# A change to a kernel

A Trainium2 kernel in raw Bass. Each change is traced through the code before it is run; then its result is given, and at the end why.

## The inputs

From the reference program:

~~~python
D_MODEL = 1024
BATCH = 1
SEQ = 1024
DEPTH = 1
DEC_BATCH = 1
DEC_SEQ = 64
PAST_LEN = 256
CHUNK = 64
W_MIX = 512
N_BRANCH = 3
POOL_WINDOWS = (2, 4, 8, 16)
POOL_GROUPS = len(POOL_WINDOWS)
POOL_GROUP_W = W_MIX // POOL_GROUPS
POOL_HIST = max(POOL_WINDOWS) - 1
SSM_GROUP_CH = 16
SSM_GROUPS = W_MIX // SSM_GROUP_CH
SSM_STATE = 64
DT_MIN = 1e-3
DT_MAX = 1e-1
FOX_HEADS = 8
FOX_HEAD_DIM = W_MIX // FOX_HEADS
Q_BLOCK = 128
FORGET_BIAS_INIT = 2.0
NEG_INF = -1e30
D_FF = 2816
CONV_W = 3
EPS = 1e-6
COL_POOL = 0
COL_SSM = W_MIX
COL_Q = 2 * W_MIX
COL_K = 3 * W_MIX
COL_V = 4 * W_MIX
COL_F = 5 * W_MIX
COL_GATE = 5 * W_MIX + FOX_HEADS
D_IN = COL_GATE + N_BRANCH * D_MODEL
kernel_name = "hybrid_pool_s5_fox_streaming_step"
~~~

The reference program's inputs, by name, type and shape:

~~~text
x_prompt: float32 [1, 1024, 1024]
x_sample: float32 [1, 64, 1024]
cache_pool: float32 [1, 1, 15, 512]
state_ssm_re: float32 [1, 1, 32, 64]
state_ssm_im: float32 [1, 1, 32, 64]
cache_k: float32 [1, 1, 256, 8, 64]
cache_v: float32 [1, 1, 256, 8, 64]
cache_logf: float32 [1, 1, 256, 8]
cache_ffn_conv: float32 [1, 1, 2, 5632]
norm_mix_g: float32 [1, 1024]
w_in: float32 [1, 1024, 5640]
b_f: float32 [1, 8]
w_pool: float32 [1, 4, 128, 128]
pool_scale: float32 [1, 512]
lam_re: float32 [1, 32, 64]
lam_im: float32 [1, 32, 64]
log_dt: float32 [1, 32]
b_re: float32 [1, 32, 64, 16]
b_im: float32 [1, 32, 64, 16]
c_re: float32 [1, 32, 16, 64]
c_im: float32 [1, 32, 16, 64]
d_skip: float32 [1, 512]
w_glu: float32 [1, 512, 512]
b_glu: float32 [1, 512]
w_branch: float32 [1, 3, 512, 1024]
w_out: float32 [1, 1024, 1024]
norm_ffn_g: float32 [1, 1024]
w_up: float32 [1, 1024, 5632]
conv_w: float32 [1, 3, 5632]
conv_b: float32 [1, 5632]
w_down: float32 [1, 2816, 1024]
norm_final_g: float32 [1024]
~~~

## The kernel

This version passes the check below. Parts that the changes do not touch are left out, as marked.

~~~python
from contextlib import ExitStack
import math
import concourse.bass as bass
from concourse import mybir
F32, F32R = mybir.dt.float32, mybir.dt.float32r
ALU, ACT, AX = mybir.AluOpType, mybir.ActivationFunctionType, mybir.AxisListType
P = 128
D = 1024
TP, TS, PAST = 1024, 64, 256
T = TP + TS
TK = T + PAST
KD = D // P
W = 512
MW = W // P
HEADS, HD = 8, 64
# ... lines 16 to 29 left out
    def __init__(self, sem, names, loop=False):
        self.sem, self.names, self.loop, self.n = sem, list(names), loop, 0
# ... lines 32 to 57 left out
def split_weights(pool, n_pairs, buf, s, first=0):
    if not first:
        pool.sem_inc(s.w_split, 2)
    with pool.Fori(first, n_pairs) as i:
        for a in range(2):
            pool.wait_ge(s.raw_ld[a], 16 * i + 16)
            pool.wait_ge(s.mm_done, 2 * i + (a + 1))
            pool.sem_inc(buf.pool_tick, 1)
            split_tile(pool, buf, s, a, 2 * i + a)
def prefetch_blocks(eng, m, nxt, sources, own=None, own_blocks=0):
    if own:
        eng.wait_ge(own.w_split, own_blocks + 2)
    for a, (src, shape) in enumerate(sources):
        eng.dma_start(shape(m.raw[:, a]), src).then_inc(nxt.raw_ld[a], 16)
def prefetch_split(pool, m, nxt, own=None, own_matmuls=0, gain=None):
    pool.sem_inc(nxt.w_split, 2)
    if own:
        pool.wait_ge(own.mm_done, own_matmuls + 2)
    for a in range(2):
        pool.wait_ge(nxt.raw_ld[a], 16)
        split_tile(pool, m, nxt, a, a, gain)
def whole(raw):
    return raw
def two_tiles(raw):
    return raw.rearrange("p (k o) c -> p k (o c)", k=MW)
class WeightSems:
    def __init__(self, sem, tag):
        self.raw_ld = [sem(f"{tag}_raw_ld{a}") for a in range(2)]
        self.w_split, self.w_hi, self.mm_done = sem(f"{tag}_w_split"), sem(f"{tag}_w_hi"), sem(f"{tag}_mm_done")
        self.w_scaled = sem(f"{tag}_w_scaled")
def three_pass(pe, out, lhs, rhs, cols, first=True, last=True, ks=range(KD)):
    (wh, wl), (xh, xl) = lhs, rhs
    c0, cn = cols
    ks = list(ks)
    for k in ks:
        for n, (w, x) in enumerate(((wh, xh), (wh, xl), (wl, xh))):
# ... lines 94 to 96 left out
class NormSems:
    def __init__(self, sem, tag):
        (self.sq_ready, self.sq_used, self.sum_done, self.root_done, self.inv_done, self.nt_ready, self.hi_ready,
         self.lo_ready) = (sem(f"{tag}_{n}") for n in ("sq_ready", "sq_used", "sum_done", "root_done", "inv_done",
                                                      "nt_ready", "hi_ready", "lo_ready"))
class NormBuffers:
    def __init__(self, sq, acc, inv, nt, ss):
        self.sq, self.acc, self.inv, self.nt, self.ss = sq, acc, inv, nt, ss
# ... lines 105 to 107 left out
def norm_scalar(act, m, b, s, split=True, squares=True):
# ... lines 109 to 112 left out
    for g, (c0, cn) in enumerate(GROUPS):
        act.wait_ge(s.sum_done, g + 1)
        act.activation(b.inv[:, c0:c0 + cn], b.ss[:, g, 0:cn], ACT.Sqrt, scale=1.0 / D,
                       bias=m.eps[:, 0:1]).then_inc(s.root_done, 1)
# ... lines 117 to 121 left out
    for g, (c0, cn) in enumerate(GROUPS):
        pe.matmul(b.ss[:, g, 0:cn], m.ones[:], b.acc[:, c0:c0 + cn], start=True, stop=True).then_inc(s.sum_done, 1)
def norm_vector(dve, m, b, s, gain, split=True, squares=True):
# ... lines 125 to 129 left out
    for g, (c0, cn) in enumerate(GROUPS):
        dve.wait_ge(s.root_done, g + 1)
        dve.reciprocal(b.inv[:, c0:c0 + cn], b.inv[:, c0:c0 + cn]).then_inc(s.inv_done, 1)
    dve.wait_ge(s.inv_done, len(GROUPS))
    if not split:
        for c0, c1 in ((0, TP // 2), (TP // 2, T)):
            for k in range(KD):
                x = m.xt[:, k, c0:c1]
                dve.scalar_tensor_tensor(out=x, in0=x, scalar=gain[:, k:k + 1], in1=b.inv[:, c0:c1],
                                         op0=ALU.mult, op1=ALU.mult).then_inc(s.nt_ready, 1)
        return
    def low(k):
        dve.wait_ge(s.hi_ready, k + 1)
        dve.wait_ge(s.nt_ready, k + 1)
        dve.tensor_tensor(m.hl[:, k], b.nt[:, k % 2], m.hh[:, k].bitcast(F32), ALU.subtract).then_inc(s.lo_ready, 1)
    for k in range(KD):
        if k >= 2:
            dve.wait_ge(s.lo_ready, k - 1)
        dve.scalar_tensor_tensor(out=b.nt[:, k % 2], in0=m.xt[:, k], scalar=gain[:, k:k + 1], in1=b.inv[:],
                                 op0=ALU.mult, op1=ALU.mult).then_inc(s.nt_ready, 1)
        if k:
            low(k - 1)
    low(KD - 1)
# ... lines 153 to 155 left out
class SsmTables:
# ... lines 157 to 189 left out
    def tensor_lam(self, pe, m):
        pe.wait_ge(self.lam_ld, 96)
        for n in range(3):
            mm = pe.transpose(self.lam_ps[:, n * G32:(n + 1) * G32], self.lam_rows[:, n], m.ident[0:G32, 0:G32])
        mm.then_inc(self.lam_turned, 1)
    def tensor_c(self, pe, m):
        pe.wait_ge(self.c_ld, 64)
        pe.wait_ge(self.lam_out, 1)
        for n, out in enumerate((self.cx_ps, self.cy_ps)):
            for k in range(MW):
                mm = pe.transpose(out[:, k * P:(k + 1) * P], self.c_rows[:, n, k], m.ident[:])
        mm.then_inc(self.c_turned, 1)
    def scalar_exp_dt(self, act):
        lre, lim, dt, fr, fi, den, ea, turn, c1, s1, t1, t2, t3 = self.small
        act.wait_ge(self.dt_ld, 16)
        act.activation(dt[:], dt[:], ACT.Exp).then_inc(*self.act_did.mark("exp_dt"))
    def scalar_exp(self, act):
        lre, lim, dt, fr, fi, den, ea, turn, c1, s1, t1, t2, t3 = self.small
        act.wait_ge(self.re_dt_ready, 1)
        act.activation(ea[:], t1[:], ACT.Exp).then_inc(*self.act_did.mark("exp_re"))
        act.activation(self.tab[:, :, R16], t1[:], ACT.Exp, scale=float(C)).then_inc(*self.act_did.mark("exp_chunk"))
# ... lines 211 to 234 left out
    def double(self, dve, re, im, n, k0, k):
# ... lines 236 to 242 left out
        dve.tensor_tensor(re[:, :, n + 1 + k0:n + 1 + k0 + k], p[0], p[1], ALU.subtract)
# ... lines 244 to 274 left out
    def vector_factors(self, dve):
# ... lines 276 to 297 left out
        self.tt(dve, fi[:], fi[:], t2[:], ALU.subtract)
# ... lines 299 to 304 left out
    def vector_square(self, dve, times):
        lre, lim, dt, fr, fi, den, ea, turn, c1, s1, t1, t2, t3 = self.small
        for _ in range(times):
# ... lines 308 to 310 left out
            self.tt(dve, c1[:], t1[:], t2[:], ALU.subtract)
# ... lines 312 to 334 left out
    def vector_b(self, dve):
# ... lines 336 to 342 left out
        self.tt(dve, q[2], self.by[:], f[0], ALU.mult)
        self.tt(dve, q[3], self.bx[:], f[1], ALU.mult)
        self.tt(dve, self.tab[:, :, B1:B1 + SC], q[0], q[1], ALU.add)
        self.tt(dve, self.tab[:, :, B2:B2 + SC], q[2], q[3], ALU.subtract)
        dve.sem_inc(self.tab_ready, 1)
    def vector_c(self, dve):
        dve.wait_ge(self.c_turned, 1)
        by_group = lambda x: x.rearrange("p (g c) -> p g c", c=SC)
        self.step(dve, dve.tensor_copy(self.tab[0:SS, :, C1:C1 + SC], by_group(self.cx_ps[0:SS])))
        self.ts(dve, self.tab[SS:P, :, C1:C1 + SC], by_group(self.cx_ps[SS:P]), -1.0, ALU.mult)
        self.ts(dve, self.tab[:, :, C2:C2 + SC], by_group(self.cy_ps[:]), -1.0, ALU.mult)
        dve.sem_inc(self.c_out, 1)
UNITS = 9
def stage_attention(nc, m, io):
    with ExitStack() as ctx:
        sb = lambda n, s, d=F32: ctx.enter_context(nc.sbuf_tensor(n, s, d))
        ps = lambda n, s: ctx.enter_context(nc.psum_tensor(n, s, F32))
        sem = StageSems(nc)
        ctx.callback(sem.close)
        GATES, N = GATES_ATT, HEADS * UNITS
        qs = sb("qs", [P, 2, T], F32R)
        kh, kl = sb("kh", [P, 2, TK], F32R), sb("kl", [P, 2, TK], F32R)
        vhl = sb("vhl", [P, 2, 11, 2 * HD], F32R)
        nck = sb("nck", [P, 2, TK])
        prob = sb("prob", [P, 3, TP])
        pth_z, ptl_z = (sb(n, [P, P + 2 * 8 * 256], F32R) for n in ("pt_hi", "pt_lo"))
        pth, ptl = (x[:, P:].rearrange("p (s b c) -> p s b c", s=2, c=256) for x in (pth_z, ptl_z))
# ... lines 370 to 391 stand in the diff
        for t in range(TAIL_PIECES):
            piece_of[N + t] = 3 * GATES - TAIL_PIECES + t
        group_of = {}
# ... lines 395 to 402 stand in the diff
            banks = (nk + 511) // 512
            return banks, nk // banks
        def key_blocks(u):
            if u < 8:
# ... lines 407 to 417 stand in the diff
        w = gate_columns(io)
        block = ctx.enter_context(nc.Block())
        @block.sync
        def _(sp):
            for h in range(HEADS):
                j, rows = h % 2, slice(h * HD, (h + 1) * HD)
                if h >= 2:
                    sp.wait_ge(score_done, UNITS * (h - 1))
                for half, src in ((0, m.qh_d), (1, m.ql_d)):
                    sp.dma_start(qs[HD * half:HD * half + HD, j].bitcast(F32), src[rows, :]).then_inc(q_ld[j], 16)
                for half in range(2):
                    for dst, src in ((kh, m.kh_d), (kl, m.kl_d)):
                        sp.dma_start(dst[HD * half:HD * half + HD, j].bitcast(F32), src[rows, :]).then_inc(k_ld[j], 16)
                if h >= 2:
                    sp.wait_ge(top_done, UNITS * (h - 1))
                sp.dma_start(nck[:, j], m.nc_d[h:h + 1, :].partition_broadcast(P)).then_inc(nck_ld[j], 16)
                if h >= 2:
                    sp.wait_ge(pv_done, 5 * (h - 1))
                for half, src in ((0, m.vh_d), (1, m.vl_d)):
                    dst = vhl[:, :, :, half * HD:(half + 1) * HD].bitcast(F32)
                    by_tile = lambda r0, r1: src[r0:r1, rows].rearrange("(k p) d -> p k d", p=P)
                    sp.dma_start(dst[:, j, 0:8], by_tile(0, TP)).then_inc(v_ld[j], 16)
                    sp.dma_start(dst[0:TS, j, 8], src[TP:T, rows]).then_inc(v_ld[j], 16)
                    sp.dma_start(dst[:, j, 9:11], by_tile(T, TK)).then_inc(v_ld[j], 16)
                for t in range(2 + (GATES * h + 7) // HEADS, 2 + (GATES * (h + 1) + 7) // HEADS):
                    sp.wait_ge(ws.w_split, t + 1)
# ... lines 444 to 488 stand in the diff
                if part != 1:
                    if g == 0:
                        pe.wait_ge(ws.w_split, t + 3)
                    if p:
                        pe.wait_ge(gate_raw, p)
                ks = range(KD) if part is None else range(part * KD // 2, (part + 1) * KD // 2)
                mm = three_pass(pe, gp[:, 0:GROUPS[g][1]], (lambda k: m.wh[:, t % 2, k], lambda k: m.wl[:, t % 2, k]),
                                (lambda k: m.hh[:, k], lambda k: m.hl[:, k]), GROUPS[g], first=part != 1, last=part != 0, ks=ks)
                if part != 0:
                    mm.then_inc(ws.mm_done if g == 2 else gate_mm, 1)
            def turn(n):
                nq = extent(n)[0]
# ... lines 501 to 513 stand in the diff
                blocks = key_blocks(2 * q + 1 if q < 4 else 8)
                def turned(part, part_z, b, cn):
                    if q == 4 or b < len(blocks) - 1:
                        return part[0:cn, g % 2, b, 0:nq]
# ... lines 518 to 531 stand in the diff
            score(1)
            for n in range(N + 2):
                if n in group_of:
                    pv(group_of[n])
                if n in half_of:
                    gate_piece(*half_of[n])
                elif n in piece_of:
                    gate_piece(piece_of[n])
                if n + 2 < N:
                    score(n + 2)
                if n < N:
                    turn(n)
        @block.scalar
        def _(act):
            for a in range(2):
                act.sem_inc(o_st[a], 32)
# ... lines 548 to 555 stand in the diff
                act.wait_ge(gate_raw, p + 1)
                act.activation(gout[:, c0:c0 + cn], gout[:, c0:c0 + cn], ACT.Tanh, scale=0.5).then_inc(gate_out, 1)
            def gate_store(p):
                t, g = divmod(p, 3)
                c0, cn = GROUPS[g]
# ... lines 561 to 567 stand in the diff
                if u < 8:
                    nb = len(blocks)
                    ins = act.activation(pth[:, slot, 0:nb, c0:c0 + P],
                                         pp[:, n % 2, 0:nb * P].rearrange("p (b c) -> p b c", c=P), ACT.Copy)
                else:
                    for b, (_, cn, _) in enumerate(blocks):
                        ins = act.activation(pth[0:cn, slot, b, 0:TS], pp[0:cn, n % 2, b * P:b * P + TS], ACT.Copy)
                ins.then_inc(p_hi, 1)
            def out_high(g):
                nq = group(g)[2]
                act.wait_ge(o_sum_done, g + 1)
                act.wait_ge(o_st[g % 2], 32 * (g // 2) + 32)
                act.activation(oh[:, g % 2, 0:nq], o_sum[:, g % 2, 0:nq], ACT.Copy).then_inc(o_hi, 1)
            def out_part(g):
                nq = group(g)[2]
                act.wait_ge(pv_done, g + 1)
                if g:
                    act.wait_ge(o_sum_done, g)
                act.activation(o_part[:, 0:nq], op[HD:P, 0:nq], ACT.Copy).then_inc(o_part_done, 1)
            def out_store(g):
                h, q, nq, _ = group(g)
                act.wait_ge(o_lo, g + 1)
                for dst, src in ((m.yh_d, oh), (m.yl_d, ol)):
                    act.dma_start(dst[2, h * HD:(h + 1) * HD, 256 * q:256 * q + nq],
                                  src[:, g % 2, 0:nq].bitcast(F32)).then_inc(o_st[g % 2], 16)
            for p in range(HEAD_PIECES):
                gate(p)
                gate_store(p)
            exp(0)
            for n in range(N + 3):
                if 1 <= n <= N:
                    prob_high(n - 1)
                if n in group_of:
                    out_part(group_of[n])
                if n + 1 < N:
                    exp(n + 1)
                if n in group_of:
                    out_high(group_of[n])
                if n in piece_of:
                    gate(piece_of[n])
                    gate_store(piece_of[n])
                if n - 1 in group_of:
                    out_store(group_of[n - 1])
        @block.vector
# ... lines 612 to 621 stand in the diff
                banks, cn = score_banks(n)
                by_bank = lambda t: t.rearrange("p (b c) -> p b c", b=banks)
# ... lines 624 to 633 stand in the diff
                dve.wait_ge(exp_done, n + 1)
                dve.reciprocal(inv[0:nq, x:x + 1], total[0:nq, x:x + 1]).then_inc(inv_done, 1)
                dve.wait_ge(inv_done, n + 1)
                dve.tensor_scalar(prob[0:nq, x, 0:nk], prob[0:nq, x, 0:nk], inv[0:nq, x:x + 1], None,
                                  ALU.mult).then_inc(norm_done, 1)
            def out_low(g):
                nq = group(g)[2]
                dve.wait_ge(o_hi, g + 1)
                dve.wait_ge(o_sum_done, g + 1)
                dve.tensor_tensor(ol[:, g % 2, 0:nq], o_sum[:, g % 2, 0:nq], oh[:, g % 2, 0:nq].bitcast(F32),
                                  ALU.subtract).then_inc(o_lo, 1)
            def out_sum(g):
                nq = group(g)[2]
                dve.wait_ge(o_part_done, g + 1)
                if g >= 2:
# ... lines 649 to 655 stand in the diff
                if u < 8:
                    nb = len(blocks)
                    ins = dve.tensor_tensor(ptl[:, slot, 0:nb, c0:c0 + P],
                                            pp[:, n % 2, 0:nb * P].rearrange("p (b c) -> p b c", c=P),
                                            pth[:, slot, 0:nb, c0:c0 + P].bitcast(F32), ALU.subtract)
                else:
                    for b, (_, cn, _) in enumerate(blocks):
                        ins = dve.tensor_tensor(ptl[0:cn, slot, b, 0:TS], pp[0:cn, n % 2, b * P:b * P + TS],
                                                pth[0:cn, slot, b, 0:TS].bitcast(F32), ALU.subtract)
                ins.then_inc(p_lo, 1)
            def gate_scale(p):
                t, g = divmod(p, 3)
                c0, cn = GROUPS[g]
                dve.wait_ge(*((ws.mm_done, t + 3) if g == 2 else (gate_mm, pieces_before(p) + 1)))
                if t:
                    dve.wait_ge(g_st[g], 16 * t)
                dve.tensor_tensor(gout[:, c0:c0 + cn], gp[:, 0:cn], m.inv_b[:, c0:c0 + cn], ALU.mult).then_inc(gate_raw, 1)
            for p in range(HEAD_PIECES):
                gate_scale(p)
            row_max(0)
            row_max(1)
            for n in range(N + 3):
                if n < N:
                    normalise(n)
                if n - 1 in group_of:
                    out_low(group_of[n - 1])
                if 1 <= n <= N:
# ... lines 683 to 685 left out
                if n in piece_of:
                    gate_scale(piece_of[n])
                if n + 2 < N:
                    row_max(n + 2)
def split_tile(pool, m, s, a, n, gain=None):
    if gain is not None:
        pool.tensor_tensor(m.raw[:, a], m.raw[:, a], gain, ALU.mult).then_inc(s.w_scaled, 1)
        pool.wait_ge(s.w_scaled, n + 1)
    pool.tensor_copy(m.wh[:, a], m.raw[:, a]).then_inc(s.w_hi, 1)
    pool.wait_ge(s.w_hi, n + 1)
    pool.tensor_tensor(m.wl[:, a], m.raw[:, a], m.wh[:, a].bitcast(F32), ALU.subtract).then_inc(s.w_split, 1)
def by_channel(gain):
    return gain.unsqueeze(2).to_broadcast([P, KD, P])
# ... lines 699 to 703 left out
def stage_entry(nc, m, io):
    with ExitStack() as ctx:
        sb = lambda n, s, d=F32: ctx.enter_context(nc.sbuf_tensor(n, s, d))
        ps = lambda n, s: ctx.enter_context(nc.psum_tensor(n, s, F32))
        sem = StageSems(nc)
        ctx.callback(sem.close)
        U0, S0 = HIST, HIST + TP + HIST
        UP = S0 + TS
# ... lines 712 to 761 left out
        const, sq_done, root_done, invc_done, diag_done, bc_done, inv_done = (
            sem(n) for n in ("const_done", "sq_done", "root_done", "invc_done", "diag_done", "bc_done", "inv_done"))
        x_turned, x_out, x_hi, x_lo, vec_done, vec_out = (
            sem(n) for n in ("x_turned", "x_out", "x_hi", "x_lo", "vec_done", "vec_out"))
        w_scaled, w_hi, w_split, tile_mm, f_mm, mix_mm, evac = (
            sem(n) for n in ("w_scaled", "w_hi", "w_split", "tile_mm", "f_mm", "mix_mm", "evac"))
# ... lines 768 to 799 left out
        def _(sp):
# ... lines 801 to 804 left out
            def load_w(t):
                sp.wait_ge(w_split, t - 1)
                sp.dma_start(m.raw[:, t % 2], columns(t)).then_inc(w_ld[t % 2], 16)
# ... lines 808 to 836 left out
            def store_tokens(job):
# ... lines 838 to 841 left out
                if kind == "v":
                    outs += [((m.vh_d[0:TP], m.vh_d[TP:T]), tokh, tok_hi, n + 1, toklh_st[a]),
                             ((m.vl_d[0:TP], m.vl_d[TP:T]), tokl, tok_lo, n + 1, toklh_st[a])]
                for (dst_p, dst_s), src, done, count, st in outs:
# ... lines 846 to 848 left out
                    sp.dma_start(dst_s[:, cols], src[0:TS, a, 8]).then_inc(st, 16)
# ... lines 850 to 857 left out
            for i, job in enumerate(JOBS):
# ... lines 859 to 871 left out
                if job == ("v", 0):
                    sp.wait_ge(f_sums, 2)
                    for c0, c1, s0 in ((0, TP, 0), (TP, T, TP + PAST), (T, TK, TP)):
                        sp.dma_start(m.nc_d[:, c0:c1], fq[:, s0:s0 + c1 - c0]).then_inc(nc_st, 16)
                if job == ("v", 2):
                    sp.wait_ge(f_out, 1)
                    sp.dma_start(io["logf_p"][0, 0].rearrange("(j p) h -> p j h", p=P), fout[:, 0:8]).then_inc(fout_st, 16)
                    sp.dma_start(io["logf_s"][0, 0], fout[0:TS, 8]).then_inc(fout_st, 16)
# ... lines 880 to 889 left out
            for a in range(2):
                sp.wait_ge(w_split, len(TILES) - 1 + a)
                sp.dma_start(m.raw[:, a], gates[:, :, a * P:(a + 1) * P]).then_inc(m.gate_ws.raw_ld[a], 16)
# ... lines 893 to 910 left out
        def _(pool):
            pool.memset(m.ident[:], 0.0).then_inc(const, 1)
# ... lines 913 to 916 left out
            pool.affine_select(out=m.ident[:], in_=m.ident[:], compare_op=ALU.not_equal, fill=1.0, base=0,
                               pattern=[[-1, P]], channel_multiplier=1).then_inc(const, 1)
            pool.wait_ge(g_out, 1)
            gain = by_channel(m.gain1[:])
            for t in range(len(TILES)):
                a = t % 2
                pool.wait_ge(w_ld[a], 16 * (t // 2) + 16)
                pool.tensor_tensor(m.raw[:, a], m.raw[:, a], gain, ALU.mult).then_inc(w_scaled, 1)
                if t >= 2:
                    pool.wait_ge(tile_mm, t - 1)
                pool.wait_ge(w_scaled, t + 1)
                pool.tensor_copy(m.wh[:, a], m.raw[:, a]).then_inc(w_hi, 1)
                pool.wait_ge(w_hi, t + 1)
                pool.tensor_tensor(m.wl[:, a], m.raw[:, a], m.wh[:, a].bitcast(F32), ALU.subtract).then_inc(w_split, 1)
            pool.sem_inc(m.gate_ws.w_split, 2)
            pool.wait_ge(m.gate_ws.raw_ld[0], 16)
            pool.wait_ge(tile_mm, len(TILES) - 1)
            split_tile(pool, m, m.gate_ws, 0, 0, gain)
        @block.tensor
        def _(pe):
            pe.wait_ge(const, 5)
            pe.wait_ge(g_ld, 16)
            pe.transpose(acc[0][:, 0, 0:KD], grow[:], m.ident[0:KD, 0:KD]).then_inc(g_turned, 1)
            def turn_x(j):
# ... lines 941 to 944 left out
                for k in range(KD):
                    mm = pe.transpose(by_k[j % 2][:, k, 0:cn], xtok[0:cn, j % 4, k * P:(k + 1) * P], m.ident[0:cn, 0:cn])
                mm.then_inc(x_turned, 1)
            def group(i, t, g):
                a, b = i % 2, t % 2
                return three_pass(pe, acc[a][:, g, 0:GROUPS[g][1]], (lambda k: m.wh[:, b, k], lambda k: m.wl[:, b, k]),
                                  (lambda k: m.hh[:, k], lambda k: m.hl[:, k]), GROUPS[g])
            def turn_z(job, part):
# ... lines 953 to 958 left out
                for n in range(n0, n1):
                    c0, cn = TOK[n]
                    mm = pe.transpose(tr[0:cn, b, (n - n0) * P:(n - n0 + 1) * P], z[:, z_of[job] % 2, c0:c0 + cn], m.ident[:])
# ... lines 962 to 972 left out
            pe.wait_ge(w_split, 1)
# ... lines 974 to 986 left out
            for i, job in enumerate(JOBS):
# ... lines 988 to 993 left out
                else:
                    pe.wait_ge(inv_done, 3)
# ... lines 996 to 1008 left out
                else:
                    t = tile_of[job]
                    pe.wait_ge(w_split, t + 1)
# ... lines 1012 to 1063 left out
        def _(act):
            act.dma_start(grow[:], io["norm_mix_g"][0].rearrange("(k p) -> k p", p=P)).then_inc(g_ld, 16)
            for t in range(2):
                act.dma_start(m.raw[:, t], columns(t)).then_inc(w_ld[t], 16)
            act.wait_ge(const, 5)
            for j, (c0, cn) in enumerate(TOK):
# ... lines 1070 to 1072 left out
                act.activation(junk[0:cn], xtok[0:cn, j % 4], ACT.Square, accum_out=ss[0:cn, j:j + 1]).then_inc(sq_done, 1)
# ... lines 1074 to 1076 left out
            act.activation(root, ss, ACT.Sqrt, scale=1.0 / D, bias=m.eps[:, 0:1]).then_inc(root_done, 1)
# ... lines 1078 to 1081 left out
            for g, (c0, cn) in enumerate(GROUPS):
                act.activation(m.inv_b[:, c0:c0 + cn], acc[1][:, g, 0:cn], ACT.Copy).then_inc(inv_done, 1)
            def high(job):
                p = z_of[job]
                act.wait_ge(evac, JOBS.index(job) + 1)
                if p >= 2:
                    act.wait_ge(qk_st[p % 2], 32 * (p // 2))
                act.activation(zh[:, p % 2], z[:, p % 2], ACT.Copy).then_inc(part_hi, 1)
            def tokens_high(job):
# ... lines 1091 to 1098 left out
                act.activation(tokh[0:TS, n % 2, 8], tok[0:TS, x % 2, 8], ACT.Copy).then_inc(tok_hi, 1)
# ... lines 1100 to 1118 left out
            act.activation(fe[:, 0:T], fe[:, 0:T], ACT.Exp).then_inc(f_exp, 1)
            act.wait_ge(f_exp, 1)
            act.activation(fe[:, 0:T], fe[:, 0:T], ACT.Ln, bias=m.ones[0:HEADS, 0:1]).then_inc(f_exp, 1)
# ... lines 1122 to 1146 left out
        def _(dve):
# ... lines 1148 to 1155 left out
            dve.tensor_copy(m.gain1[:], acc[0][:, 0, 0:KD]).then_inc(g_out, 1)
            for j, (c0, cn) in enumerate(TOK):
                x, hi = xr[:, :, c0:c0 + cn], m.hh[:, :, c0:c0 + cn]
                dve.wait_ge(x_out, j + 1)
                dve.tensor_copy(hi, x).then_inc(x_hi, 1)
                dve.wait_ge(x_hi, j + 1)
                dve.tensor_tensor(m.hl[:, :, c0:c0 + cn], x, hi.bitcast(F32), ALU.subtract).then_inc(x_lo, 1)
# ... lines 1163 to 1165 left out
            for j, (c0, cn) in enumerate(TOK):
                dve.tensor_scalar(diag[:, c0:c0 + cn], m.ident[:, 0:cn], invc[:, j:j + 1], None, ALU.mult).then_inc(diag_done, 1)
            dve.wait_ge(inv_done, 3)
# ... lines 1169 to 1199 left out
            def low(job):
                p = z_of[job]
                dve.wait_ge(part_hi, p + 1)
                dve.tensor_tensor(zl[:, p % 2], z[:, p % 2], zh[:, p % 2].bitcast(F32), ALU.subtract).then_inc(part_lo, 1)
# ... lines 1204 to 1220 left out
            def tokens_low(job):
# ... lines 1222 to 1224 left out
                dve.tensor_tensor(tokl[0:TS, n % 2, 8], tok[0:TS, x % 2, 8], tokh[0:TS, n % 2, 8].bitcast(F32),
                                  ALU.subtract).then_inc(tok_lo, 1)
# ... lines 1227 to 1231 left out
            def windows(g):
# ... lines 1233 to 1235 left out
                for k in range(g + 1):
                    lo, h = 2 ** (k + 1) - 1, 2 ** k
# ... lines 1238 to 1245 left out
                dve.tensor_tensor(d[:, 0:C], d[:, 0:C], up[:, U0:U0 + C], ALU.subtract).then_inc(d_done, 1)
            def pooled_low(g):
                dve.wait_ge(d_hi, g + 1)
                dve.tensor_tensor(dl, pool_d[g], dh.bitcast(F32), ALU.subtract).then_inc(d_lo, 1)
# ... lines 1250 to 1266 left out
            dve.tensor_tensor(wf[:], wf[:], m.gain1[:].unsqueeze(2).to_broadcast([P, KD, HEADS]), ALU.mult).then_inc(wf_scaled, 1)
# ... lines 1268 to 1272 left out
            dve.tensor_tensor(wfl[:], wf[:], wfh[:].bitcast(F32), ALU.subtract).then_inc(wf_lo, 1)
# ... lines 1274 to 1282 left out
            dve.tensor_tensor(cvl, cv, cvh.bitcast(F32), ALU.subtract).then_inc(cv_lo, 1)
# ... lines 1284 to 1304 left out
            dve.tensor_copy(fn[:, TP:TP + PAST], clfn).then_inc(f_step, 1)
            dve.wait_ge(f_step, 4)
            dve.wait_ge(f_exp, 2)
            dve.tensor_tensor(fn[:, 0:TP], fe[:, 0:TP], fq[:, 0:TP], ALU.subtract).then_inc(f_step, 1)
            dve.tensor_tensor(fn[:, TP + PAST:TK], fe[:, TP:T], fq[:, TP:T], ALU.subtract).then_inc(f_step, 1)
# ... lines 1310 to 1323 left out
            dve.tensor_scalar(fout[0:TS, 8], tr[0:TS, 1, 8 * HEADS:9 * HEADS], -1.0, None, ALU.mult).then_inc(f_out, 1)
# ... lines 1325 to 1336 left out
            dve.tensor_tensor(wpl[:], wp[:], wph[:].bitcast(F32), ALU.subtract).then_inc(wp_lo, 1)
# ... lines 1338 to 1364 left out
GATES_ATT = 11
# ... lines 1366 to 1368 left out
def mix_engines(nc, m, io, sems):
    ps, sem = m.bank, lambda n: sems(f"mix_{n}")
# ... lines 1371 to 1374 left out
    with ExitStack() as outer:
        y = outer.enter_context(nc.sbuf_tensor("y", [P, MW, T], F32))
        with ExitStack() as inner:
            sb = lambda n, s, d=F32: inner.enter_context(nc.sbuf_tensor(n, s, d))
# ... lines 1379 to 1389 left out
        with ExitStack() as inner:
            sb = lambda n, s, d=F32: inner.enter_context(nc.sbuf_tensor(n, s, d))
# ... lines 1392 to 1403 left out
    tm_ld, fin_st, consts, fin_mm, fin_out = (sem(n) for n in ("tm_ld", "fin_st", "consts", "fin_mm", "fin_out"))
    g_st, g_ld = [sem(f"gate_st{g}") for g in range(3)], [sem("g_ld0"), sem("g_ld1")]
    piece_mm, gate_raw, gate_out = (sem(n) for n in ("piece_mm", "gate_raw", "gate_out"))
    b2_ld, even_mm, prod_done, sum_done, hi, lo = (sem(n) for n in (
        "b2_ld", "even_mm", "prod_done", "sum_done", "hi", "lo"))
    ws, gws = m.merge_ws, m.gate_ws
# ... lines 1410 to 1436 left out
    def sync(sp):
# ... lines 1438 to 1443 left out
        def load_gate(n):
            sp.wait_ge(gws.w_split, n + 1)
            sp.dma_start(m.raw[:, n % 2], gate_w[:, :, n * P:(n + 1) * P]).then_inc(gws.raw_ld[n % 2], 16)
        def load_glu(a):
            sp.wait_ge(gws.w_split, 24 + a + 1)
            sp.dma_start(two_tiles(m.raw[:, a]),
                         column_blocks(io["w_glu"][0], MW)[:, :, 2 * a * P:2 * (a + 1) * P]).then_inc(ws.raw_ld[a], 16)
        def load_branch(n, i):
            a = i % 2
            sp.wait_ge(ws.w_split, 2 + 4 * ORDER.index(n) + i + 1)
            sp.dma_start(two_tiles(m.raw[:, a]), column_blocks(io["w_branch"][0, n], MW)[:, :, 2 * i * P:2 * (i + 1) * P]
                         ).then_inc(ws.raw_ld[a], 16)
        def toeplitz(t):
            sp.wait_ge(*act_did.at(f"kp{t}"))
            sp.wait_ge(*dve_did.at(f"kp{t}"))
            if t == 0:
                sp.wait_ge(consts, 2)
# ... lines 1461 to 1488 left out
        sp.wait_ge(ws.mm_done, 4)
# ... lines 1490 to 1502 left out
        for a in range(2):
            if a:
                sp.wait_ge(lo, MW)
                sp.dma_start(m.xt[:, MW:KD], m.xt_d[:, MW:KD]).then_inc(m.x_ld[1], 16)
            sp.wait_ge(ws.w_split, 12 + a + 3)
            sp.dma_start(m.raw[:, a], w_out[:, :, a * P:(a + 1) * P]).then_inc(m.out_ws.raw_ld[a], 16)
        sp.wait_ge(fin_st, 64)
    def gpsimd(pool):
# ... lines 1511 to 1527 left out
        def gate_split(n):
            pool.wait_ge(gws.raw_ld[n % 2], 16 * (n // 2) + 16)
# ... lines 1530 to 1544 left out
        pool.sem_inc(ws.w_split, 2)
        for a in range(2):
            pool.wait_ge(ws.raw_ld[a], 16)
            pool.wait_ge(piece_mm, tiles_done(22 + a - GATE0))
            split_tile(pool, m, ws, a, a)
        split_weights(pool, 7, m, ws, first=1)
        pool.sem_inc(m.out_ws.w_split, 2)
        for a in range(2):
            pool.wait_ge(m.out_ws.raw_ld[a], 16)
            pool.wait_ge(ws.mm_done, 12 + a + 3)
            split_tile(pool, m, m.out_ws, a, a)
    def tensor(pe):
        pe.sem_inc(ws.mm_done, 2)
        def gate_pieces(t, slot):
            for p in pieces(t, slot):
                n, g = GATE0 + p // 3, p % 3
                if g == 0:
                    pe.wait_ge(gws.w_split, n + 3)
# ... lines 1563 to 1575 left out
        pe.wait_ge(consts, 2)
        for t in tiles:
# ... lines 1578 to 1635 left out
            if t == MW - 1:
                pe.wait_ge(ws.w_split, 3)
# ... lines 1638 to 1652 left out
        part(0, 1, operand["glu"], [3]).then_inc(ws.mm_done, 1)
        pe.wait_ge(ws.w_split, 4)
        for c in range(2):
            pe.wait_ge(*act_did.at(f"sig{c}"))
            part(1, c, operand["glu"], tiles).then_inc(ws.mm_done if c else even_mm, 1)
# ... lines 1658 to 1660 left out
        for ph, n in enumerate(ORDER):
# ... lines 1662 to 1667 left out
            for d in range(KD):
                a, c = d // 2 % 2, d % 2
                if c == 0:
                    pe.wait_ge(ws.w_split, 2 + 4 * ph + d // 2 + 3)
# ... lines 1672 to 1675 left out
                part(a, c, operand[n], tiles).then_inc(ws.mm_done if c else even_mm, 1)
    def scalar(act):
        def gate_pieces(t, slot):
            for p in pieces(t, slot):
                n, (c0, cn) = GATE0 + p // 3, GROUPS[p % 3]
                act.wait_ge(gate_raw, p + 1)
                act.activation(gout[:, c0:c0 + cn], gout[:, c0:c0 + cn], ACT.Tanh, scale=0.5).then_inc(gate_out, 1)
# ... lines 1683 to 1743 left out
        for o in tiles:
            act.wait_ge(*((ws.mm_done, o // 2 + 3) if o % 2 else (even_mm, o // 2 + 1)))
            if o >= 2:
                act.wait_ge(*dve_did.at(f"r{o - 2}"))
            for g, (c0, cn) in enumerate(GROUPS):
                ins = act.activation(sig[:, o % 2, c0:c0 + cn], acc[o % 2][:, g, 0:cn], ACT.Sigmoid,
                                     bias=m.vec[:, 32 + o:33 + o])
# ... lines 1751 to 1758 left out
        for ph in (1, 2):
            for d in range(KD):
                gate_load(ph, d)
                if ph == 2 and d % 2:
                    for e in (d - 1, d):
                        act.wait_ge(sum_done, 17 + e)
                        act.activation(hh[:, e * T:(e + 1) * T], merged[:, e * T:(e + 1) * T], ACT.Copy,
                                       scale=0.5).then_inc(hi, 1)
    def vector(dve):
# ... lines 1768 to 1775 left out
        def y_low(k):
            dve.wait_ge(*act_did.at(f"gelu_hi{k}_3"))
            dve.tensor_tensor(m.hl[:, k], y[:, k], m.hh[:, k].bitcast(F32), ALU.subtract).then_inc(
# ... lines 1779 to 1789 left out
        dve.memset(d0[:, :, 0:1], 0.0).then_inc(consts, 2)
        dve.wait_ge(consts, 2)
        gate_pieces(0, "start")
        for t in tiles:
# ... lines 1794 to 1834 left out
            dve.tensor_tensor(x1[:], x1[:], x2[:], ALU.subtract).then_inc(*mark("d1"))
# ... lines 1836 to 1881 left out
        for o in tiles:
            dve.wait_ge(*act_did.at(f"r_hi{o}"))
            dve.tensor_tensor(yl[:, o], y[:, o], yh[:, o].bitcast(F32), ALU.subtract).then_inc(*dve_did.mark(f"r_lo{o}"))
        def gated(ph, d):
            c, at = d % 2, 8 * ph + d
            dve.wait_ge(g_ld[c], 16 * (at // 2) + 16)
            dve.wait_ge(*((ws.mm_done, 2 + 4 * ph + d // 2 + 3) if c else (even_mm, 2 + 4 * ph + d // 2 + 1)))
# ... lines 1889 to 1914 left out
def out_engines(nc, m, io, sems, ctx):
    sb = lambda n, s, d=F32: ctx.enter_context(nc.sbuf_tensor(n, s, d))
    sem = lambda n: sems(f"out_{n}")
# ... lines 1918 to 1928 left out
    inv = sb("n2_inv", [P, T])
# ... lines 1930 to 1937 left out
    raw_ld, zeroed, last_turned, last_out, st, final_mm, final_add = (
# ... lines 1939 to 1942 left out
    turned, ssq_done, final_root, final_inv = (sem(n) for n in ("turned", "ssq_done", "final_root", "final_inv"))
# ... lines 1944 to 1950 left out
    blocks = ("g0", "v0", "down0", "down1", "g1", "v1")
# ... lines 1952 to 1993 left out
        for j, (c0, cn) in enumerate(TOK):
# ... lines 1995 to 2001 left out
    def gpsimd(pool):
# ... lines 2003 to 2005 left out
        def split(i, n, blk, ld):
            hi, lo = (dwh, dwl) if blk[0] == "d" else (m.wh, m.wl)
# ... lines 2008 to 2181 left out
    def scalar(act):
# ... lines 2183 to 2188 left out
        def high(k):
            act.wait_ge(hh_free, k + 1)
            act.activation(m.hh[:, k], m.xt[:, k], ACT.Copy).then_inc(s2.hi_ready, 1)
# ... lines 2192 to 2197 left out
        for g, (c0, cn) in enumerate(GROUPS):
            act.wait_ge(s2.sum_done, g + 1)
            act.activation(inv[:, c0:c0 + cn], n2_sum[g][:, 0:cn], ACT.Sqrt, scale=1.0 / D,
                           bias=m.eps[:, 0:1]).then_inc(s2.root_done, 1)
        def half(i, h, j):
# ... lines 2203 to 2212 left out
            act.activation(cv[:, a], up[:, a, 2:UP], ACT.Identity, scale=m.cw2[:, bass.ds(f, 1)],
                           bias=m.vec[:, bass.ds(f + 36, 1)]).then_inc(*act_did.mark(f"base_{h}{j}"))
        def last_half():
# ... lines 2216 to 2222 left out
            for g, (c0, cn) in enumerate(CONV):
                act.wait_ge(v1_raw, g + 1)
                act.activation(cv[:, 1, c0:c0 + cn], up[:, 1, c0 + 2:c0 + 2 + cn], ACT.Identity, scale=m.cw2[:, f:f + 1],
                               bias=m.vec[:, 36 + f:37 + f]).then_inc(v1_base, 1)
# ... lines 2227 to 2250 left out
        for j, (_, cn) in enumerate(TOK):
            act.wait_ge(turned, j + 1)
            act.activation(cv[0:cn, 0, 0:D], token_bank(j)[0:cn].rearrange("p b c -> p (b c)"), ACT.Square,
                           accum_out=ssq[0:cn, j:j + 1]).then_inc(ssq_done, 1)
            act.wait_ge(ssq_done, j + 1)
            act.activation(root[0:cn, j:j + 1], ssq[0:cn, j:j + 1], ACT.Sqrt, scale=1.0 / D,
                           bias=m.eps[0:cn, 0:1]).then_inc(final_root, 1)
    def vector(dve):
# ... lines 2259 to 2287 left out
        for g, (c0, cn) in enumerate(GROUPS):
# ... lines 2289 to 2295 left out
        def raw(i, h, j):
# ... lines 2297 to 2318 left out
        def low(i, j):
            dve.wait_ge(*act_did.at(f"hi{j}", i))
            dve.wait_ge(*dve_did.at(f"s{j}", i))
            dve.tensor_tensor(al[:, j], s_[:], ah[:, j].bitcast(F32), ALU.subtract).then_inc(*dve_did.mark(f"lo{j}"))
        def add(i, d, first=False):
# ... lines 2324 to 2428 left out
def stage_rest(nc, m, io):
    with ExitStack() as ctx:
# ... lines 2431 to 2439 left out
        def _(sp):
# ... lines 2441 to 2443 left out
        def _(pool):
# ... lines 2445 to 2447 left out
        def _(pe):
# ... lines 2449 to 2451 left out
        def _(act):
# ... lines 2453 to 2455 left out
        def _(dve):
# ... lines 2457 to 2470 left out
def build(nc, io, stages=99):
# ... lines 2472 to 2484 left out
    with ExitStack() as ctx:
        sb = lambda n, s, d=F32: ctx.enter_context(nc.sbuf_tensor(n, s, d))
        m.ident, m.ones, m.eps = sb("ident", [P, P]), sb("ones", [P, P]), sb("eps", [P, 1])
        m.vec, m.cw01, m.cw2, m.chist = sb("vec", [P, 80]), sb("cw01", [P, 88]), sb("cw2", [P, 44]), sb("chist", [P, 88])
        m.raw = sb("w_raw", [P, 2, 8, P])
        m.wh, m.wl = sb("w_hi", [P, 2, 8, P], F32R), sb("w_lo", [P, 2, 8, P], F32R)
        m.gain1, m.inv_b = sb("gain1", [P, KD]), sb("inv_b", [P, T])
# ... lines 2492 to 2516 left out
~~~

## The check

Each version is built for the chip and then run in the instruction-level simulator with its race detector on. The run must end, and the outputs must be finite and agree with the reference within bounds. A version can fail by a data race, a semaphore race, a deadlock, NaN or inf, wrong values, a read of memory that it has not written, or a refusal by the build. The simulator fills memory that was never written with NaN and refuses most reads of bytes that still belong to an earlier tile.

## Change 1, to the kernel above

~~~diff
--- before.py
+++ after.py
@@ -370,22 +370,22 @@
         oh, ol = sb("o_hi", [HD, 2, 256], F32R), sb("o_lo", [HD, 2, 256], F32R)
         o_part, o_sum = sb("o_part", [HD, 256]), sb("o_sum", [HD, 2, 256])
         gout = sb("gate_out", [P, T])
-        mask, maskr, identr = prob[:, 2, 0:384], sb("mask_r", [P, 384], F32R), sb("ident_r", [P, P], F32R)
-        row = sb("row_stats", [P, 4, 3])
-        top, ntop, total, inv = (row[:, n] for n in range(4))
+        mask = sb("mask", [P, P])
+        row = sb("row_stats", [P, 3, 3])
+        ntop, total, inv = (row[:, n] for n in range(3))
         gp, sp_, pp, op = ps("gate_ps", [P, 512]), ps("score_ps", [P, TP]), ps("turn_ps", [P, 2, TP]), ps("o_ps", [P, 512])
         ws = m.gate_ws
         q_ld, k_ld, nck_ld, v_ld = ([sem(f"{n}{a}") for a in range(2)] for n in ("q_ld", "k_ld", "nck_ld", "v_ld"))
         o_st, g_st = m.o_st, m.g_st
-        consts, score_done, turn_done, pv_done, gate_mm = (sem(n) for n in (
-            "mask_done", "score_done", "turn_done", "pv_done", "gate_mm"))
-        top_done, ntop_done, inv_done, norm_done, p_lo, o_lo, o_sum_done, o_part_done = (sem(n) for n in (
-            "top_done", "ntop_done", "inv_done", "norm_done", "p_lo", "o_lo", "o_sum_done", "o_part_done"))
+        consts, masked, score_done, turn_done, pv_done, gate_mm = (sem(n) for n in (
+            "mask_done", "masked", "score_done", "turn_done", "pv_done", "gate_mm"))
+        top_done, inv_done, norm_done, p_lo, o_lo, o_sum_done, o_part_done = (sem(n) for n in (
+            "top_done", "inv_done", "norm_done", "p_lo", "o_lo", "o_sum_done", "o_part_done"))
         exp_done, p_hi, o_hi, gate_out, gate_raw = (sem(n) for n in (
             "exp_done", "p_hi", "o_hi", "gate_out", "gate_raw"))
         HEAD_PIECES, TAIL_PIECES = 2, 2
         middle = 3 * GATES - HEAD_PIECES - TAIL_PIECES
-        units = [n for n in range(N) if n < 8 or n % UNITS not in (0, 7)]
+        units = [n for n in range(N) if n < UNITS or n % UNITS not in (5, 7)]
         assert len(units) == 2 * middle
         half_of = {n: (HEAD_PIECES + i // 2, i % 2) for i, n in enumerate(units)}
         piece_of = {n: p for n, (p, part) in half_of.items() if part}
@@ -395,8 +395,10 @@
         for h in range(HEADS):
             for q, u in enumerate((3, 5, 7, 9, 10)):
                 group_of[UNITS * h + u] = 5 * h + q
+        def unit(n):
+            return (7, 6, 5, 4, 3, 2, 1, 0, 8)[n % UNITS]
         def extent(n):
-            u = n % UNITS
+            u = unit(n)
             return (P, u * P, P * (u + 1), 0) if u < 8 else (TS, TP, TS + PAST, TP)
         def score_banks(n):
             nk = max(extent(n)[2], 256)
@@ -407,11 +409,12 @@
                 return [(P * k, P, k) for k in range(u + 1)]
             return [(0, TS, 8), (TS, P, 9), (TS + P, P, 10)]
         def pt_slot(n):
-            h, u = divmod(n, UNITS)
-            return (5 * h + u // 2) % 2, P * (u % 2)
+            h, i = divmod(n, UNITS)
+            return (5 * h + i // 2) % 2, P * (unit(n) % 2)
         def group(g):
-            h, q = divmod(g, 5)
-            return h, q, 256 if q < 4 else TS, UNITS * h + (2 * q + 1 if q < 4 else 8)
+            h, i = divmod(g, 5)
+            q = (3, 2, 1, 0, 4)[i]
+            return h, q, 256 if q < 4 else TS, UNITS * h + (2 * i + 1 if i < 4 else 8)
         def pieces_before(p):
             t, g = divmod(p, 3)
             return 2 * t + g
@@ -444,45 +447,68 @@
                     sp.dma_start(m.raw[:, t % 2], w[:, :, t * P:(t + 1) * P]).then_inc(ws.raw_ld[t % 2], 16)
         @block.gpsimd
         def _(pool):
+            def add_mask(n):
+                h, u = n // UNITS, unit(n)
+                j = h % 2
+                if u == 8:
+                    return
+                if u == 7:
+                    pool.wait_ge(nck_ld[j], 16 * (h // 2 + 1))
+                else:
+                    pool.wait_ge(top_done, n)
+                keys = nck[:, j, u * P:(u + 1) * P]
+                pool.tensor_tensor(keys, keys, mask[:], ALU.add).then_inc(masked, 1)
+                if u == 7:
+                    keys = nck[0:TS, j, TP:T]
+                    pool.tensor_tensor(keys, keys, mask[0:TS, 0:TS], ALU.add).then_inc(masked, 1)
+            def scale(t):
+                pool.wait_ge(ws.raw_ld[t % 2], 16 * (t // 2) + 16)
+                pool.tensor_tensor(m.raw[:, t % 2], m.raw[:, t % 2], by_channel(m.gain1[:]), ALU.mult).then_inc(ws.w_scaled, 1)
+            def high(t):
+                pool.wait_ge(ws.w_scaled, t + 1)
+                pool.wait_ge(ws.mm_done, t + 1)
+                pool.tensor_copy(m.wh[:, t % 2], m.raw[:, t % 2]).then_inc(ws.w_hi, 1)
+            def low(t):
+                pool.wait_ge(ws.w_hi, t + 1)
+                pool.tensor_tensor(m.wl[:, t % 2], m.raw[:, t % 2], m.wh[:, t % 2].bitcast(F32), ALU.subtract).then_inc(ws.w_split, 1)
             for zero in (pth_z, ptl_z):
                 pool.memset(zero[:, 0:P].bitcast(F32), 0.0)
-            pool.memset(mask, 0.0).then_inc(consts, 1)
+            pool.memset(mask[:], 0.0).then_inc(consts, 1)
             pool.wait_ge(consts, 1)
-            pool.affine_select(out=mask, in_=mask, compare_op=ALU.is_ge, fill=-1e30, base=P,
-                               pattern=[[-1, 384]], channel_multiplier=1).then_inc(consts, 1)
-            pool.wait_ge(consts, 2)
-            pool.tensor_copy(maskr[:], mask).then_inc(consts, 1)
-            pool.tensor_copy(identr[:], m.ident[:]).then_inc(consts, 1)
+            pool.affine_select(out=mask[:], in_=mask[:], compare_op=ALU.is_ge, fill=-1e30, base=0,
+                               pattern=[[-1, P]], channel_multiplier=1).then_inc(consts, 1)
             pool.wait_ge(ws.raw_ld[1], 16)
             split_tile(pool, m, ws, 1, 1, by_channel(m.gain1[:]))
-            for t in range(2, GATES + 1):
-                pool.wait_ge(ws.raw_ld[t % 2], 16 * (t // 2) + 16)
-                pool.wait_ge(ws.mm_done, t + 1)
-                split_tile(pool, m, ws, t % 2, t, by_channel(m.gain1[:]))
+            pool.wait_ge(consts, 2)
+            for n in range(2):
+                add_mask(n)
+            free_at = {n: p // 3 + 2 for n, p in piece_of.items() if p % 3 == 2}
+            for n in range(N):
+                if n + 2 in free_at and free_at[n + 2] <= GATES:
+                    scale(free_at[n + 2])
+                if n + 2 < N:
+                    add_mask(n + 2)
+                if n in free_at and free_at[n] <= GATES:
+                    high(free_at[n])
+                if n - 1 in free_at and free_at[n - 1] <= GATES:
+                    low(free_at[n - 1])
         @block.tensor
         def _(pe):
             pe.sem_inc(ws.mm_done, 2)
             def score(n):
                 nq, q0, nk, k0 = extent(n)
-                h, u = divmod(n, UNITS)
+                h, i = divmod(n, UNITS)
                 j = h % 2
-                if u == 0:
+                if i == 0:
                     pe.wait_ge(q_ld[j], 32 * (h // 2 + 1))
                     pe.wait_ge(k_ld[j], 64 * (h // 2 + 1))
-                if n == 0:
-                    pe.wait_ge(consts, 4)
-                else:
+                if n:
                     pe.wait_ge(top_done, n)
                 banks, cn = score_banks(n)
                 for b in range(banks):
                     c, out = k0 + b * cn, sp_[0:nq, 512 * b:512 * b + cn]
                     pe.matmul(out, qs[:, j, q0:q0 + nq], kh[:, j, c:c + cn], start=True, stop=False)
-                    mm = pe.matmul(out, qs[:, j, q0:q0 + nq], kl[:, j, c:c + cn], start=False, stop=b < banks - 1)
-                if u < 8:
-                    m0 = 0 if u else P
-                    mm = pe.matmul(out[:, cn - 256:cn], identr[:], maskr[:, m0:m0 + 256], start=False, stop=True)
-                else:
-                    mm = pe.matmul(sp_[0:TS, 0:TS], identr[0:TS, 0:TS], maskr[0:TS, P:P + TS], start=False, stop=True)
+                    mm = pe.matmul(out, qs[:, j, q0:q0 + nq], kl[:, j, c:c + cn], start=False, stop=True)
                 mm.then_inc(score_done, 1)
             def gate_piece(p, part=None):
                 t, g = divmod(p, 3)
@@ -501,13 +527,13 @@
                 pe.wait_ge(norm_done, n + 1)
                 if n >= 2:
                     pe.wait_ge(p_lo, n - 1)
-                for k, (c, cn, _) in enumerate(key_blocks(n % UNITS)):
+                for k, (c, cn, _) in enumerate(key_blocks(unit(n))):
                     mm = pe.transpose(pp[0:cn, n % 2, k * P:k * P + nq], prob[0:nq, n % 3, c:c + cn], m.ident[0:nq, 0:nq])
                 mm.then_inc(turn_done, 1)
             def pv(g):
                 h, q, nq, n = group(g)
-                pe.wait_ge(p_lo, n + 1)
-                if q == 0:
+                pe.wait_ge(p_hi, n + 1)
+                if q == 3:
                     pe.wait_ge(v_ld[h % 2], 96 * (h // 2 + 1))
                 if g:
                     pe.wait_ge(o_sum_done, g)
@@ -518,14 +544,16 @@
                     zero = part_z[:, 0:P]
                     half = P + (g % 2 * 8 + b) * 256 + P
                     return bass.AP(tensor=zero.tensor, offset=zero.offset, ap=[zero.ap[0], [half, 2], [1, P]])
+                def high(b):
+                    _, cn, t = blocks[b]
+                    return pe.matmul(op[:, 0:nq], vhl[0:cn, h % 2, t], turned(pth, pth_z, b, cn), start=b == 0,
+                                     stop=b == len(blocks) - 1)
+                for b in range(len(blocks) - 1):
+                    high(b)
+                pe.wait_ge(p_lo, n + 1)
                 for b, (_, cn, t) in enumerate(blocks):
-                    hi, lo = turned(pth, pth_z, b, cn), turned(ptl, ptl_z, b, cn)
-                    if b == 0:
-                        pe.matmul(op[:, 0:nq], vhl[0:cn, h % 2, t], hi, start=True, stop=False)
-                    pe.matmul(op[0:HD, 0:nq], vhl[0:cn, h % 2, t, 0:HD], lo, start=False, stop=False)
-                    if b:
-                        mm = pe.matmul(op[:, 0:nq], vhl[0:cn, h % 2, t], hi, start=False, stop=b == len(blocks) - 1)
-                mm.then_inc(pv_done, 1)
+                    pe.matmul(op[0:HD, 0:nq], vhl[0:cn, h % 2, t, 0:HD], turned(ptl, ptl_z, b, cn), start=False, stop=False)
+                high(len(blocks) - 1).then_inc(pv_done, 1)
             for p in range(HEAD_PIECES):
                 gate_piece(p)
             score(0)
@@ -548,8 +576,8 @@
             def exp(n):
                 nq, _, nk, _ = extent(n)
                 x = n % 3
-                act.wait_ge(ntop_done, n + 1)
-                act.activation(prob[0:nq, x, 0:nk], prob[0:nq, x, 0:nk], ACT.Exp, bias=ntop[0:nq, x:x + 1],
+                act.wait_ge(top_done, n + 1)
+                act.activation(prob[0:nq, x, 0:nk], prob[0:nq, x, 0:nk], ACT.Exp, scale=-1.0, bias=ntop[0:nq, x:x + 1],
                                accum_out=total[0:nq, x:x + 1]).then_inc(exp_done, 1)
             def gate(p):
                 c0, cn = GROUPS[p % 3]
@@ -561,7 +589,7 @@
                 act.wait_ge(gate_out, p + 1)
                 act.dma_start(m.gate_d[t * P:(t + 1) * P, c0:c0 + cn], gout[:, c0:c0 + cn]).then_inc(g_st[g], 16)
             def prob_high(n):
-                u = n % UNITS
+                u = unit(n)
                 act.wait_ge(turn_done, n + 1)
                 slot, c0 = pt_slot(n)
                 blocks = key_blocks(u)
@@ -612,10 +640,11 @@
         def _(dve):
             def row_max(n):
                 nq, _, nk, k0 = extent(n)
-                h, u = divmod(n, UNITS)
+                h, i = divmod(n, UNITS)
                 x = n % 3
-                if u == 0:
+                if i == 0:
                     dve.wait_ge(nck_ld[h % 2], 16 * (h // 2 + 1))
+                dve.wait_ge(masked, UNITS * h + (i + 2 if i % 8 else 2))
                 dve.wait_ge(score_done, n + 1)
                 if n >= 3:
                     dve.wait_ge(turn_done, n - 2)
@@ -624,10 +653,8 @@
                 scores = sp_[0:nq, 0:512 * banks].rearrange("p (b c) -> p b c", b=banks)[:, :, 0:nk // banks]
                 dve.tensor_tensor_reduce(out=by_bank(prob[0:nq, x, 0:nk]), in0=scores,
                                          in1=by_bank(nck[0:nq, h % 2, k0:k0 + nk]),
-                                         scale=1.0, scalar=-3.0e38, op0=ALU.add, op1=ALU.max,
-                                         accum_out=top[0:nq, x:x + 1]).then_inc(top_done, 1)
-                dve.wait_ge(top_done, n + 1)
-                dve.tensor_scalar(ntop[0:nq, x:x + 1], top[0:nq, x:x + 1], -1.0, None, ALU.mult).then_inc(ntop_done, 1)
+                                         scale=-1.0, scalar=3.0e38, op0=ALU.add, op1=ALU.min,
+                                         accum_out=ntop[0:nq, x:x + 1]).then_inc(top_done, 1)
             def normalise(n):
                 nq, _, nk, _ = extent(n)
                 x = n % 3
@@ -649,7 +676,7 @@
                     dve.wait_ge(o_lo, g - 1)
                 dve.tensor_tensor(o_sum[:, g % 2, 0:nq], op[0:HD, 0:nq], o_part[:, 0:nq], ALU.add).then_inc(o_sum_done, 1)
             def prob_low(n):
-                u = n % UNITS
+                u = unit(n)
                 dve.wait_ge(p_hi, n + 1)
                 slot, c0 = pt_slot(n)
                 blocks = key_blocks(u)
~~~

### Trace

1. The hunks in order:
 - Buffers: `mask` becomes its own [P, P] tile, `maskr`, `identr` and `top` go, and `row` shrinks. Semaphore `masked` is added and `ntop_done` removed. `units` now skips residues 5 and 7 and keeps all of head 0.
 - `unit(n)` reverses the order to 7..0, 8; `extent`, `pt_slot` and `group` follow.
 - Pool gains `add_mask`, `scale`, `high` and `low`. The `split_tile` loop over t = 2..11 is replaced by a loop over n driven by `free_at`.
 - - PE: `score` loses its mask matmuls and the `consts` wait; `turn` uses `unit(n)`; `pv` issues the high products but the last first after `p_hi`, then the low ones and the last high one after `p_lo`.
 - ACT: `exp` waits `top_done` with scale -1; `prob_high` uses `unit(n)`.
 - - DVE: `row_max` waits `masked` and makes the negated maximum directly; `prob_low` uses `unit(n)`.

2. Space and legality. `mask_r` (1536 bytes per partition) and `ident_r` (512) go, and `mask` (512) comes, so SBUF use falls. `add_mask` on Pool touches only `nck` and `mask`, both in SBUF, so the PSUM restriction on GpSimd is not met.

3. Piece counts. N = 8·9 = 72. `units` holds 9 entries for head 0 and 7·7 = 49 for the others, 58 in all. `middle` is 33 - 2 - 2 = 29, and 2·29 = 58, so the assertion holds.

4. Does the mask reach the right keys? For n = 0, u = 7: columns 896:1024 get the mask, then `nck[0:TS, j, TP:T]` gets its corner for unit 8. For n = 1, u = 6: columns 768:896, after `top_done` reaches 1. Unit 7 reads columns 0:1024, so that wait protects its read. Units 6 to 0 never read a block masked for a later query unit. The affine condition p - c >= 0 keeps keys c <= p. The mask is causal.

5. `masked` counts. Each head adds 2 for unit 7 and 1 for each of seven others, 9 in all. `row_max` waits 9h + 2 at i = 0, 9h + 3 at i = 1, 9h + 9 at i = 7 and 9h + 2 at i = 8. Only Pool increments it. The reload of `nck` for head h waits `top_done` at 9(h - 1), which comes after head h - 2's last unit, and each mask write precedes a `row_max` that waited for it. The counts agree.

6. Sign of the maximum. `scale=-1.0`, `op1=ALU.min` gives -(score + nck) in `prob` and its minimum, -max, in `ntop`. `Exp` with scale -1 and bias `ntop` gives exp(s - max). Masked entries hold 1e30 and go to exp(-1e30) = 0. This takes the scale to apply to the sum before the reduction; the Trainium skill does not say. `top_done` now rises with the instruction that writes both `prob` and `ntop`, so dropping `ntop_done` loses no order.

7. Does the order of `pv` hold? At g = 0, n is 1: `p_hi` at 2 precedes the high matmuls and `p_lo` at 2 precedes the low ones. Block 0 high carries `start=True` on all 128 output partitions, and the last high block carries `stop=True`. The low products add onto bits already set. For slot reuse, `prob_high(4)` waits `turn_done` 5, and `turn(4)` is issued after `pv(0)` at loop n = 3. The Trainium skill's TensorE page says matmuls complete in program order. That closes the reuse.

8. The Pool weight loop. `half_of` sends units 0 and 1 to piece 2, so `piece_of[1] = 2`; then `piece_of[3] = 3`, `piece_of[5] = 4`, `piece_of[7] = 5`. Only pieces with p % 3 == 2 enter `free_at`: `free_at[1] = 0 + 2 = 2`, `free_at[7] = 1 + 2 = 3`, and at the tail piece 32 gives `free_at[73] = 12`, which exceeds GATES and is skipped.

9. Who scales tile 2? `scale(free_at[n + 2])` runs for n from 0, so the first key it tests is 2. Key 1 would need n = -1. Before the loop stand `split_tile(pool, m, ws, 1, 1, ...)` and two `add_mask` calls, and no `scale(2)`. So tile 2 is never scaled. Tile 3 has its call at n = 5.

10. What does the missing call do? `w_scaled` on `m.gate_ws` rises once in the entry stage (`split_tile(..., 0, 0, gain)`) and once for tile 1 here, giving 2. At Pool iteration n = 0, keys 2, 0 and -1 are absent, and only `add_mask(2)` runs. At n = 1, key 3 is absent, `add_mask(3)` runs after `top_done` 3, and then `free_at[1]` calls `high(2)`, whose first line is `pool.wait_ge(ws.w_scaled, t + 1)`, a wait for 3.

11. Can anything else raise `w_scaled` to 3? Its printed increments on this semaphore set are `split_tile` and `scale`, both on Pool's own stream. The next `scale(3)` sits at iteration 5, behind the blocked wait. Pool stops for good.

12. Who else stops? `add_mask(4)` is never issued, so `masked` stays at 2 + 1 + 1 + 1 = 5. `row_max(4)` waits for 4 + 2 = 6. DVE blocks there, `top_done` stays at 4, and `score(5)` on PE waits for 5. SP's load of tile 4 waits `w_split` 5 while it stands at 4. No engine can release Pool.

13. Weighing. Masking, signs, slots and the new PE order hold as far as the printed lines go. The omitted `scale(2)` is independent of timing and is met within the first few units. The forecast is a hang: Pool waits on `w_scaled` >= 3 with no increment left ahead of it, and the other engines wait behind it.

Verdict before the run: it deadlocks (chance of passing: 2 in 100).

### Result

The version deadlocked.

~~~text
DeadlockException: Deadlock detected!
simulate(): machine quiescent with 11 timeline(s) still parked — deadlock:
  Core 0: PL waits for an instruction of its own.
  The program has branches, so an instruction said to be still to come may never run.
  Core 0: PL is stuck at I-3411 (EventSemaphore, just before kernel.py:470): gate_w_scaled (Sem105) is 2 and must be >= 3. PL I-3422 (TensorTensor, kernel.py:466) would add 1, but comes 6 instructions after this wait, on the same engine; 20 more instructions would add to it.
  Core 0: PE is stuck at I-3778 (Matmult, kernel.py:510): top_done (Sem164) is 4 and must be >= 5. DVE I-14848 (ISA, kernel.py:654) would add 1, but comes 2 instructions after I-6526, where DVE is stuck; 67 more instructions would add to it.
  Core 0: ACT is stuck at I-5720 (Activation, kernel.py:580): top_done (Sem164) is 4 and must be >= 5. DVE I-14848 (ISA, kernel.py:654) would add 1, but comes 2 instructions after I-6526, where DVE is stuck; 67 more instructions would add to it.
  Core 0: DVE is stuck at I-6526 (EventSemaphore, just before kernel.py:654): masked (Sem159) is 5 and must be >= 6. PL I-3414 (TensorTensor, kernel.py:460) would add 1, but comes 2 
~~~

## Trying a fix

Steps 9 to 11 found this fault. The message shows Pool stuck with `gate_w_scaled` at 2 and 3 needed, inside `high(2)`; the increment six instructions later is `scale(3)`. The repair must supply `scale(2)` before `high(2)`. Key 1 is the only key below 2.

~~~diff
--- before.py
+++ after.py
@@ -483,4 +483,5 @@
             for n in range(2):
                 add_mask(n)
+            scale(2)
             free_at = {n: p // 3 + 2 for n, p in piece_of.items() if p % 3 == 2}
             for n in range(N):
~~~

`scale(2)` brings `w_scaled` to 3 before `high(2)`. Its own wait, `raw_ld[0]` at 32, is met by SP's head 0 loads, which need `w_split` only at 3. Later scalings come two units early, after their loads can be issued, and end with tile 11. No space is added. The remaining risk is a fault hidden by the hang, chiefly where `tensor_tensor_reduce` applies `scale=-1.0`; the printed counts favour a pass. Chance of passing: 88 in 100.

The patched version passed the check.

The run confirms that `scale(2)` ends the hang and that the check finds no second fault behind it; the patched version was not run on a chip. The patch cures the fault, adds no wait beyond those `scale` makes for every tile, and keeps the early scaling. It could also stand before the first two `add_mask` calls. In the forecast, `w_split` at 3 holds for tile 2's load; tile 3's needs 4 (`sp.wait_ge(ws.w_split, t + 1)`).

## Why change 1 failed

The deciding rule is in the code: Pool's one in-order stream waits for tile 2's increment, which no `scale(2)` makes, and every other increment of `w_scaled` stands behind the wait. Before the change, `split_tile` scaled, waited and copied within one call for every t from 2 to `GATES`, so no tile could miss its scaling. A chip would hang too (not run); the Trainium skill's page on debugging hangs lists unsatisfiable semaphore waits as a cause.

The trace in hindsight. Steps 8 to 11 decided it, and they hold; step 12 follows the stop to the other engines correctly.

The doubt in step 6, whether `scale=-1.0` applies to the sum before the minimum, is settled for the simulator: the patched version keeps those lines. The mask counts, the sign and the new `pv` order likewise pass there.

To carry over. When a per-tile sequence is split into stages issued ahead by a lookahead index, list the first keys by hand and check that the loop's start, or code before it, emits the early stage for every key smaller than the lookahead.
